# A change to a kernel

A Trainium2 kernel in Tile. Each change is traced through the code before it is run; then its result is given, and at the end why.

## The inputs

From the reference program:

~~~python
D_MODEL = 1024
BATCH = 1
SEQ = 256
DEPTH = 2
CHUNK = 64
SB_BLOCK = 128
EPS = 1e-6
GLA_HEADS = 4
GLA_HEAD_K = 64
GLA_HEAD_V = 128
GLA_DK = GLA_HEADS * GLA_HEAD_K
GLA_DV = GLA_HEADS * GLA_HEAD_V
GLA_GATE_RANK = 16
GLA_GATE_NORMALIZER = 16.0
SB_HEADS = 8
SB_HEAD_DIM = 64
SB_D = SB_HEADS * SB_HEAD_DIM
MIX_WIDTH = GLA_DV + SB_D
IN_WIDTH = 2 * GLA_DK + 2 * GLA_DV + GLA_GATE_RANK + 3 * SB_D
CONV_WIDTH = 31
D_FF = -(-8 * D_MODEL // (3 * 256)) * 256
N_EVEN = (DEPTH + 1) // 2
N_ODD = DEPTH // 2
DEPTH_2 = 1
GRID_W = 64
CTX_LEN = 256
MLA_HEADS = 4
MLA_Q_LORA = 256
MLA_KV_LORA = 128
MLA_NOPE = 128
MLA_ROPE = 64
MLA_V = 128
MLA_WIDTH = MLA_HEADS * MLA_V
ROPE_BASE = 10000.0
ATTN_BLOCK = 128
HG_HEADS = 4
HG_K = 128
HG_V = 64
HG_WIDTH = HG_HEADS * HG_V
HG_CHUNK = 64
FN_GROUPS = 4
FN_GROUP_DIM = 64
FN_WIDTH = FN_GROUPS * FN_GROUP_DIM
MIX_WIDTH_2 = MLA_WIDTH + HG_WIDTH + FN_WIDTH
FFN_HIDDEN = -(-8 * D_MODEL // (3 * 256)) * 256
O_CQ = 0
def setup_inputs(seed=0):
    out = dict(first_inputs(seed))
    for name, value in second_inputs(seed + 1).items():
        if name != "x":
            out[name + "_2"] = value
    return out
def setup_inputs(seed=0):
    import zlib
    import numpy as np
    out = dict(_drawn_inputs(seed))
    spreads = {}
    factors = {'hy_sb_q_norm': 4.834,
     'hy_sb_k_norm': 5.265,
     'cv_b_pw1': 5.537,
     'cv_b_dw': 2.832,
     'cv_ln_b': 5.964,
     'cv_b_pw2': 3.645,
     'ctx_2': 3.852,
     'b_mod_2': 2.721,
     'norm1_g_2': 8.0,
     'norm2_g_2': 16.706,
     'q_norm_g_2': 8.0,
     'kv_norm_g_2': 8.0,
     'hg_norm_g_2': 8.0}
    for name, (base, spread) in spreads.items():
        noise = np.random.default_rng([zlib.crc32(name.encode()), seed]).standard_normal(out[name].shape)
        drawn = base * np.exp(spread * noise) if base else spread * noise
        out[name] = __import__('jax').numpy.asarray(drawn.astype(out[name].dtype))
    for name, factor in factors.items():
        out[name] = (out[name] * factor).astype(out[name].dtype)
    return out
~~~

## The kernel

This version passes the check below. Parts that the changes do not touch are left out, as marked.

~~~python
import math
from contextlib import ExitStack
import numpy as np
import concourse.bass as bass
import concourse.tile as tile
from concourse import mybir
from concourse._compat import with_exitstack
F32 = mybir.dt.float32
F32R = mybir.dt.float32r
U8 = mybir.dt.uint8
AF = mybir.ActivationFunctionType
ALU = mybir.AluOpType
AX = mybir.AxisListType
PSUM = bass.MemoryType.PSUM
P = 128
T = 256
D = 1024
KT = 8
DFF = 2816
FT = DFF // P
EPS = 1e-6
LV = 7
WPRIO = 100
VEC = {}
# ... lines 25 to 32 left out
NVEC = _n
def table(entries):
    tab, n = {}, 0
    for name, w in entries:
        tab[name] = (n, w)
        n += w
    return tab, n
C1, NC1 = table((("ones", 128), ("ident", 128), ("bd64", 128)))
CL, NCL = table((("suf16", 128), ("ind16", 2), ("tri", 128), ("past", 128), ("nones", 128)))
CX, NCX = table((("sufs", 128), ("pres", 128)))
CM, NCM = table((("cm", 1792),))
CF, NCF = table((("cs64", 256), ("ct", 512), ("st", 512)))
CR, NCR = table((("cos", 256), ("sin", 256), ("perm", 128)))
CPE = (3, 4, 5, 6, 7)
NCV = 9 * 31 + 1 + 32 * len(CPE)
XW = T + 2
WARM = 11
RATE = 3
F0A, F0B = 1, 2
BESIDE = "hhkqh0h1h2hhhf3"
KO = (0, 1, 2, 6, 7, 4, 5, 3)
# ... lines 54 to 61 left out
    def put(name, a):
        for key, tab in (("c1", C1), ("cl", CL), ("cx", CX), ("cm", CM), ("cf", CF), ("cr", CR)):
            if name in tab:
                o, w = tab[name]
                c[key][:, o:o + w] = np.asarray(a).reshape(128, w)
# ... lines 67 to 77 left out
        half, slot = divmod(lv + 1, 4)
# ... lines 79 to 128 left out
def pack_b(w, order=None):
    k, n = w.shape
    kt = k // 128
    a = w.reshape(kt, 128, n // 128, 128).transpose(2, 1, 0, 3)
    if order is not None:
        a = a[np.asarray(order)]
    a = a.reshape(-1, 2, 128, kt * 128).transpose(0, 2, 1, 3)
    return np.ascontiguousarray(a.reshape(a.shape[0], 128, 2 * kt * 128))
def pack_a(w, nblk):
    k, n = w.shape
    kt = k // 128
    a = w.reshape(nblk, kt // nblk, 128, n).transpose(0, 2, 1, 3)
    return np.ascontiguousarray(a.reshape(nblk, 128, (kt // nblk) * n))
def pack_down(w):
    a = w.reshape(2, 11, 128, 8, 128).transpose(3, 0, 2, 1, 4)
    return np.ascontiguousarray(a.reshape(16, 128, 11 * 128))
def fm(a):
    return np.ascontiguousarray(a.T.reshape(8, 128, 256).transpose(1, 0, 2).reshape(128, 2048))
def layout(inp):
# ... lines 148 to 151 left out
    def pv(name, a):
        s, w = VEC[name]
        vec[:, s:s + w] = a.reshape(w, 128).T
# ... lines 155 to 210 left out
    o["w_hi"] = pack_a(w[:, 1984:2240], 1)
    o["w_hg"] = pack_b(w[:, 2240:2496])
    o["w_fn"] = pack_b(w[:, 2496:2752])
    wq = g["w_uq_2"][0].reshape(256, 4, 192)
# ... lines 215 to 221 left out
    o["w_o2"] = pack_b(g["w_out_2"][0])
    o["w_gu2"] = pack_b(g["w_gate_up_2"][0], [a for j in range(FT) for a in (j, FT + j)])
    o["w_dn2"] = pack_down(g["w_down_2"][0])
    return o
class Net:
    def __init__(self, ctx, tc, ap, out, stop=None):
        self.ctx, self.tc, self.nc, self.ap, self.out, self.stop = ctx, tc, tc.nc, ap, out, stop
        self.last_mm = {}
        self.act_cls, self.act_pre, self.act_ops = None, None, []
        self.n = 0
        self.paced, self.rate = [], 0
        self.lane, self.turn = None, {"a": 1, "s": 1}
    def name(self, s):
        self.n += 1
        return f"{s}_{self.n}"
    def t(self, pool, shape, tag, dt=F32, bufs=None):
        kw = {} if bufs is None else {"bufs": bufs}
        return pool.tile(list(shape), dt, tag=tag, name=self.name(tag), **kw)
    def ps(self, shape, tag="a"):
        lane = self.lane
        if lane is None:
            self.turn[tag] = lane = 1 - self.turn[tag]
        return self.t(self.pp, shape, f"{tag}{lane}")
    def mm(self, pt, out, lhsT, rhs, start, stop):
        self.last_prod = i = self.nc.tensor.matmul(out, lhsT, rhs, start=start, stop=stop)
        self.order(pt, i)
    def order(self, pt, i):
        key = id(pt)
        prev = self.last_mm.get(key)
        if prev is not None:
            self.after(i, prev[1])
        self.last_mm[key] = (pt, i)
    def tr(self, pt, out, in_):
        k = in_.shape[0]
        i = self.nc.tensor.transpose(out, in_, self.c1("ident")[:k, :k])
        self.order(pt, i)
    def mm3(self, pt, out, a, b, n, ks=None):
        for i, k in enumerate(ks or range(n)):
            ah, al = a(k)
            bh, bl = b(k)
            self.mm(pt, out, ah, bh, i == 0, False)
            self.mm(pt, out, ah, bl, False, False)
            self.mm(pt, out, al, bh, False, i == n - 1)
    def c1(self, name):
        o, w = C1[name]
        return self.c1t[:, o:o + w]
    def cl(self, name):
        o, w = CL[name]
        return self.clt[:, o:o + w]
    def cf(self, name):
        o, w = CF[name]
        return self.cft[:, o:o + w]
    def cr(self, name):
        o, w = CR[name]
        return self.crt[:, o:o + w]
    def v(self, name, j=0, n=1):
        o, w = VEC[name]
        return self.vec[:, o + j:o + j + n]
    def wblk(self, src, cuts=None, prio=WPRIO, after=None):
        f = src.shape[-1]
        with self.tc.high_priority(offset=prio):
            raw = self.t(self.wp, [P, 2048], "wraw", bufs=3)
            self.last_load = i = self.nc.sync.dma_start(out=raw[:, :f], in_=src)
            if after is not None:
                self.after(i, after)
            return self.cutsplit(raw, cuts or [f // 2, f // 2])
    def cutsplit(self, raw, cuts):
        nc = self.nc
        parts, o = [], 0
        for c in cuts:
            h = self.t(self.wp, [P, 1024], "wh", F32R, bufs=3)
            l = self.t(self.wp, [P, 1024], "wl", F32R, bufs=3)
            x = raw[:, o:o + c]
            self.last_hi = nc.scalar.activation(h[:, :c], x, AF.Copy)
            self.last_lo = i = nc.vector.tensor_tensor(l[:, :c], x, h[:, :c].bitcast(F32), op=ALU.subtract)
            parts.append((h, l))
            o += c
            self.pace(i)
        return parts
    def pace(self, i):
        for _ in range(self.rate):
            if not self.paced:
                return
            self.after(self.paced.pop(0)(), i)
    def act(self, out, in_, func, **kw):
        cls = {AF.Exp: "natural_log_exp_and_others", AF.Ln: "natural_log_exp_and_others",
               AF.Silu: "silu_and_others", AF.Sigmoid: "sigmoid_and_others"}[func]
        if self.act_cls != cls:
            p = self.nc.scalar.preload_act_table_set(cls)
            for q in self.act_ops:
                self.after(p, q)
            self.act_cls, self.act_pre, self.act_ops = cls, p, []
        i = self.nc.scalar.activation(out, in_, func, **kw)
        self.after(i, self.act_pre)
        self.act_ops.append(i)
        return i
    def after(self, i, prev):
        self.tc.add_manual_dep(
            i.ins, prev.ins.name,
            mybir.DependencyInfo(mybir.DependencyClass.NoSync, mybir.DependencyReason.DATA),
            reason="order")
    def xtiles(self):
        x = self.xset()
        return [(x[:, k, 0, 0:T], x[:, k, 1, 0:T]) for k in range(KT)]
    def xshift(self, j):
        nc = self.nc
        x = self.xset()
        sh = self.mod[:, j:j + KT].unsqueeze(2).to_broadcast([P, KT, 2])
        nc.scalar.activation(x[:, :, 0, T:XW], sh, AF.Copy)
        nc.vector.tensor_tensor(
            x[:, :, 1, T:XW], sh, x[:, :, 0, T:XW].bitcast(F32), op=ALU.subtract)
        return [[(x[:, k, 0, 0:n], x[:, k, 1, 0:n]) for k in range(KT)] for n in (T, XW)]
    def xset(self):
        x = self.t(self.xp, [P, 2 * KT * XW], "x", F32R)
        return x.rearrange("p (k i t) -> p k i t", k=KT, i=2)
    def col_b(self, w, kt, x, pt, out, ks=None):
        wh, wl = w
        self.mm3(pt, out, lambda k: (wh[:, k * P:(k + 1) * P], wl[:, k * P:(k + 1) * P]),
                 lambda k: x[k], kt, ks)
    def rows_a(self, parts, n, x, tt, pt, out):
        per = KT // len(parts)
        ts = slice(tt * P, (tt + 1) * P)
        self.mm3(pt, out, lambda k: (x[k][0][:, ts], x[k][1][:, ts]),
                 lambda k: tuple(w[:, (k % per) * n:(k % per + 1) * n] for w in parts[k // per]),
                 KT)
    def rstd(self, pt, n, scale, out=None):
        nc = self.nc
        v = self.t(self.tp, [P, 512], "rsv", bufs=1)
        y = self.t(self.tp, [P, 512], "rsy", bufs=1)
        u = self.t(self.tp, [P, 512], "rsu", bufs=1)
        v, y, u = v[:, :n], y[:, :n], u[:, :n]
        nc.vector.tensor_scalar(v, pt, scale, EPS, op0=ALU.mult, op1=ALU.add)
        self.act(u, v, AF.Ln)
        self.act(y, u, AF.Exp, scale=-0.5)
        nc.scalar.activation(u, y, AF.Square)
        nc.vector.tensor_tensor(u, u, v, op=ALU.mult)
        nc.vector.tensor_scalar(u, u, -0.5, 1.5, op0=ALU.mult, op1=ALU.add)
        out = y if out is None else out
        nc.vector.tensor_tensor(out, y, u, op=ALU.mult)
        return out
    def acc_sq(self, k, st, src=None, after=None, fold=True):
        nc = self.nc
        s = self.t(self.tp, [P, T], "sq", bufs=2)
        i = nc.scalar.activation(s, (src or self.h)[k], AF.Square)
        if after is not None:
            self.after(i, after)
        if k and (k < KT - 1 or fold):
            a = self.t(self.tp, [P, T], "sqa", bufs=2)
            nc.gpsimd.tensor_tensor(a, st["acc"][0], s, op=ALU.add)
            s = a
        st["acc"] = [s] if fold or k < KT - 1 else [st["acc"][0], s]
    def norm_rstd(self, st, copy=True):
        self.norm_power(st)
        return self.norm_spread(st, copy)
    def norm_power(self, st, behind=None, after=None):
        nc = self.nc
        sums = st.get("sums")
        if sums is None:
            sums = self.ps([P, 2], "s")
            acc = st["acc"]
            for tt in range(2):
                for a in acc:
                    self.mm(sums, sums[:, tt:tt + 1], a[:, tt * P:(tt + 1) * P], self.ones1,
                            a is acc[0], a is acc[-1])
                    if behind is not None:
                        self.after(self.last_prod, behind)
                        behind = None
        v = self.t(self.tp, [P, 4], "pw", bufs=2)
        i = nc.vector.tensor_scalar(v[:, 0:2], sums, 1.0 / D, EPS, op0=ALU.mult, op1=ALU.add)
        if after is not None:
            self.after(i, after)
        self.last_pow = nc.gpsimd.tensor_tensor(
            v[:, 2:4], v[:, 0:2], self.half.to_broadcast([P, 2]), op=ALU.pow)
        st["tok"] = v[:, 2:4]
    def norm_spread(self, st, copy=True, behind=None):
        nc = self.nc
        pt = self.ps([P, T], "s")
        for tt in range(2):
            self.mm(pt, pt[:, tt * P:(tt + 1) * P],
                    st["tok"][:, tt:tt + 1].to_broadcast([P, P]), self.c1("ident"), True, True)
            if tt == 0 and behind is not None:
                self.after(self.last_prod, behind)
        if not copy:
            return pt
        R = self.t(self.rp, [P, T], "rstd")
        nc.scalar.activation(R, pt, AF.Copy)
        return R
    def split_gain(self, k, gain, x):
        nc = self.nc
        nc.scalar.activation(x[k][0], self.h[k], AF.Copy, scale=gain)
        nc.vector.scalar_tensor_tensor(
            x[k][1], self.h[k], gain, x[k][0].bitcast(F32), op0=ALU.mult, op1=ALU.subtract)
    def setup(self):
        nc, tc, ctx = self.nc, self.tc, self.ctx
        e = ctx.enter_context
        self.cp = e(tc.tile_pool(name="const", bufs=1, reuse_waits="tile"))
        self.wp = e(tc.tile_pool(name="w", bufs=1, reuse_waits="tile"))
        self.xp = e(tc.tile_pool(name="x", bufs=2, reuse_waits="tile"))
        self.tp = e(tc.tile_pool(name="tmp", bufs=2, reuse_waits="tile"))
        self.rp = e(tc.tile_pool(name="rp", bufs=2, reuse_waits="tile"))
        self.pp = e(tc.tile_pool(name="ps", bufs=2, space=PSUM))
# ... lines 423 to 430 left out
        self.tri = self.t(self.cp, [P, 3 * P], "trir", F32R)
        ones = self.t(self.cp, [P, P], "ones")
        nc.vector.memset(ones, 1.0)
        pt = self.ps([P, P], "s")
# ... lines 435 to 438 left out
        self.ones, self.ones1 = ones, ones[:, 0:1]
# ... lines 440 to 450 left out
    def mixer0(self):
        nc, tc = self.nc, self.tc
        with ExitStack() as ctx:
            mp = ctx.enter_context(tc.tile_pool(name="m0", bufs=1, reuse_waits="tile"))
            t2 = ctx.enter_context(tc.tile_pool(name="m0t", bufs=2, reuse_waits="tile"))
# ... lines 456 to 460 left out
            def half(j, i):
                self.split_sb(self.first[:, (2 * j + i) * 512:(2 * j + i + 1) * 512],
                              [w[:, i * 512:(i + 1) * 512] for w in parts[j]])
# ... lines 464 to 473 left out
            with tc.tile_pool(name="sq0", bufs=1, reuse_waits="tile") as sp:
# ... lines 475 to 491 left out
            R = self.norm_spread(st)
# ... lines 493 to 630 left out
            S = {}
# ... lines 632 to 648 left out
            for dt in range(2):
# ... lines 650 to 662 left out
                nc.vector.scalar_tensor_tensor(
                    o, o, self.v("gla"), y, op0=ALU.mult, op1=ALU.mult)
                go.append(o)
            gr = []
            for b in range(2):
                sb_pair(2 + b)
                w = self.wblk(self.ap["w_gr"][b])
                for j in range(2):
                    pt = self.ps([P, T])
                    self.col_b(w[j], KT, x, pt, pt)
                    g = self.t(t2, [P, T], f"gr{j}")
                    nc.vector.tensor_tensor(g, pt, R, op=ALU.mult)
                    gr.append(g)
            for i, g in enumerate(gr):
                self.act(g, g, AF.Silu)
                nc.vector.tensor_tensor(
# ... lines 679 to 682 left out
            X = self.xtiles()
            for b in range(4):
                w = self.wblk(self.ap["w_o"][b])
                for j in range(2):
                    pt = self.ps([P, T])
                    self.col_b(w[j], KT, oX, pt, pt, (4, 5, 6, 7, 0, 1, 2, 3))
                    k = b * 2 + j
                    nc.vector.tensor_tensor(self.h[k], pt, self.h[k], op=ALU.add)
# ... lines 691 to 693 left out
    def split_ps(self, pt, x):
        nc = self.nc
        nc.scalar.activation(x[0], pt, AF.Copy)
        nc.vector.tensor_tensor(x[1], pt, x[0].bitcast(F32), op=ALU.subtract)
    def split_sb(self, a, x):
        nc = self.nc
        nc.scalar.activation(x[0], a, AF.Copy)
        nc.vector.tensor_tensor(x[1], a, x[0].bitcast(F32), op=ALU.subtract)
    def ffn(self, x, st, wgu, wdn, finish, fill=None, shift=False):
        nc, tc = self.nc, self.tc
        with ExitStack() as ctx:
            hp = ctx.enter_context(tc.tile_pool(name="hid", bufs=1, reuse_waits="tile"))
            hid = []
            for f in range(FT):
                w = self.wblk(self.ap[wgu][f])
                n = XW if shift else T
                pg = self.ps([P, n])
                self.col_b(w[0], KT, x, pg, pg)
                if f == 0:
                    self.norm_power(st, self.last_prod)
                pu = self.ps([P, n])
                self.col_b(w[1], KT, x, pu, pu)
                if f == 0:
                    R = self.norm_spread(st, behind=self.last_prod)
                g = self.t(self.tp, [P, T], "ffg", bufs=3)
                nc.vector.tensor_tensor(g, pg[:, 0:T], R, op=ALU.mult)
                if shift:
                    b = self.t(self.tp, [P, 2], "ffb", bufs=3)
                    nc.vector.tensor_copy(b[:, 0:1], pg[:, T:T + 1])
                    self.act(g, g, AF.Silu, bias=b[:, 0:1])
                    u = self.t(self.tp, [P, T], "ffy")
                    nc.vector.tensor_tensor(u, pu[:, 0:T], R, op=ALU.mult)
                    nc.vector.tensor_copy(b[:, 1:2], pu[:, T:T + 1])
                    nc.vector.scalar_tensor_tensor(
                        g, u, b[:, 1:2], g, op0=ALU.add, op1=ALU.mult)
                else:
                    self.act(g, g, AF.Silu)
                    nc.vector.tensor_tensor(g, g, pu, op=ALU.mult)
                hx = (self.t(hp, [P, T], f"hh{f}", F32R), self.t(hp, [P, T], f"hl{f}", F32R))
                self.split_sb(g, hx)
                hid.append(hx)
                if fill is not None:
                    fill(f)
            for k in range(KT):
                ws = []
                for i in range(2):
                    parts = self.wblk(self.ap[wdn][2 * k + i], [6 * P, 5 * P])
                    ws += [(parts[f // 6], f % 6) for f in range(11)]
                pt = self.ps([P, T])
                self.mm3(pt, pt,
                         lambda f: tuple(w[:, ws[f][1] * P:(ws[f][1] + 1) * P] for w in ws[f][0]),
                         lambda f: hid[f], FT)
                finish(k, pt, R)
                if fill is not None:
                    fill(FT + k)
    def ffn_first(self, x, st, l, nxt, fill=None):
        nc = self.nc
        st2 = {}
        if nxt:
            X = W = self.xtiles()
        else:
            X, W = self.xshift(0)
        def finish(k, pt, R):
            y = self.t(self.tp, [P, T], "ffy")
            nc.vector.tensor_tensor(y, pt, R, op=ALU.mult)
            nc.vector.tensor_tensor(self.h[k], self.h[k], y, op=ALU.add)
            self.split_gain(k, self.v(nxt, k) if nxt else self.G1[:, k:k + 1], X)
            self.acc_sq(k, st2)
        self.ffn(x, st, f"w_gu{l}", f"w_dn{l}", finish, fill)
        return W, st2
    def mixer1(self, x, st, keep):
        nc, tc = self.nc, self.tc
        with ExitStack() as ctx:
            mp = ctx.enter_context(tc.tile_pool(name="m1", bufs=1, reuse_waits="tile"))
            t2 = ctx.enter_context(tc.tile_pool(name="m1t", bufs=2, reuse_waits="tile"))
            dp = ctx.enter_context(tc.tile_pool(name="m1d", bufs=2, space=bass.MemoryType.DRAM))
            wdw, dmask = self.wcv[:, 0:8 * 31], self.wcv[:, 8 * 31:9 * 31 + 1]
            wdp = self.wcv[:, 9 * 31 + 1:NCV].rearrange("p (a b) -> p a b", b=32)
            cx = self.t(mp, [P, NCX], "cx")
            nc.gpsimd.dma_start(out=cx, in_=self.ap["cx"])
            nc.scalar.activation(self.tri[:, 0:2 * P], cx, AF.Copy)
            nc.scalar.activation(self.tri[:, 2 * P:], self.ones, AF.Copy)
            us = []
            self.rate = RATE
            late = []
            for c in range(KT):
                w = self.wblk(self.ap["w_pw1"][c])
                pa = self.ps([P, T])
                self.col_b(w[0], KT, x, pa, pa)
                if c == 0:
                    self.norm_power(st, self.last_prod)
                pb = self.ps([P, T])
                self.col_b(w[1], KT, x, pb, pb)
                if c == 0:
                    R = self.norm_spread(st, behind=self.last_prod)
                a = self.t(t2, [P, 2, T], "cva", bufs=1)
                nc.vector.tensor_tensor(a[:, 0, :], pa, R, op=ALU.mult)
                nc.vector.tensor_tensor(a[:, 1, :], pb, R, op=ALU.mult)
                self.act(a[:, 1, :], a[:, 1, :], AF.Sigmoid, bias=self.v("bpw1", 8 + c))
                u = self.t(t2, [P, 32 + T], "cvu") if c in CPE else self.t(mp, [P, 32 + T], f"cvu{c}")
                nc.gpsimd.memset(u[:, 0:30], 0.0)
                nc.gpsimd.memset(u[:, 30 + T:], 0.0)
                nc.vector.scalar_tensor_tensor(
                    u[:, 30:30 + T], a[:, 0, :], self.v("bpw1", c), a[:, 1, :],
                    op0=ALU.add, op1=ALU.mult)
                o = self.t(mp, [P, T], f"cvo{c}")
                us.append(o)
                while late:
                    late.pop(0)()
                if c in CPE:
                    late.append(self.conv_pe(c, u, o, wdp[:, CPE.index(c), :], dmask, t2, dp))
                else:
                    self.paced += self.conv_ve(c, u, o, wdw)
            pieces = self.ctx_rest = self.ctx_part(mp, keep)
            while late:
                late.pop(0)()
            next(pieces)
            while self.paced:
                self.paced.pop(0)()
            next(pieces)
            pmu = self.ps([P, T], "s")
            acc = us[CPE[0]]
            for c in CPE[1:-2] + tuple(c for c in range(KT) if c not in CPE) + CPE[-2:-1]:
                a = self.t(self.tp, [P, T], "sqa", bufs=2)
                nc.gpsimd.tensor_tensor(a, acc, us[c], op=ALU.add)
                acc = a
            self.mm(pmu, pmu, self.c1("ones"), acc, True, False)
            self.mm(pmu, pmu, self.c1("ones"), us[CPE[-1]], False, True)
            mu = self.t(mp, [P, T], "cmu")
            nc.scalar.activation(mu, pmu, AF.Copy, scale=1.0 / D)
            pv = self.ps([P, T], "s")
            for c in range(KT):
# ... lines 826 to 828 left out
                if 0 < c < 6:
                    a = self.t(self.tp, [P, T], "sqa", bufs=2)
                    nc.gpsimd.tensor_tensor(a, acc, sq, op=ALU.add)
                    sq = a
                acc = sq
                if c >= 5:
                    self.mm(pv, pv, self.c1("ones"), sq, c == 5, c == KT - 1)
            y = self.rstd(pv, T, 1.0 / D, self.t(mp, [P, T], "cvr"))
            xs = self.xtiles()
# ... lines 838 to 844 left out
            X = self.xtiles()
            for b in range(4):
                w = self.wblk(self.ap["w_pw2"][b])
                for j in range(2):
                    k = b * 2 + j
                    pt = self.ps([P, T])
                    self.col_b(w[j], KT, xs, pt, pt)
                    nc.vector.scalar_tensor_tensor(
                        self.h[k], pt, self.v("bpw2", k), self.h[k], op0=ALU.add, op1=ALU.add)
# ... lines 854 to 856 left out
    def conv_ve(self, c, u, o, wdw):
        nc = self.nc
        def tap(i):
            x, w = u[:, i:i + T], wdw[:, c * 31 + i:c * 31 + i + 1]
            if i == 0:
                return nc.vector.tensor_scalar(
                    o, x, w, self.v("bdw", c), op0=ALU.mult, op1=ALU.add)
            return nc.vector.scalar_tensor_tensor(o, x, w, o, op0=ALU.mult, op1=ALU.add)
        return [lambda i=i: tap(i) for i in range(31)]
# ... lines 866 to 877 left out
        def products():
            pt = self.ps([P, T], "s")
            for i in range(8):
                for q in range(4):
                    self.mm(pt, pt[q * 32:(q + 1) * 32, :], wd[:, q * 8 + i, :],
                            g[:, q, 4 * i:4 * i + T], i == 0, i == 7)
            nc.scalar.activation(o, pt, AF.Identity, bias=self.v("bdw", c))
        return products
    def mods(self, p, j0, j1, with_ctx):
# ... lines 887 to 894 left out
        raw = [None]
        def some(slot):
            left = {0: FT + 4, 16: FT + KT, 40: FT}[j0] - slot
            if left <= 0:
                return
            for j, i, m in todo[:1 if slot < FT else -(-len(todo) // left)]:
                todo.pop(0)
                if i == 0:
                    raw[0] = self.t(p, [P, D], "wm", bufs=2)
                    nc.sync.dma_start(out=raw[0], in_=self.ap["w_mod"][j])
                jk = raw[0] if i == n - 1 else self.t(p, [P, D], "mjunk", bufs=1)
                self.after(nc.vector.tensor_tensor_reduce(
                    jk, raw[0], cb[:, i, :], 1.0, 0.0, ALU.mult, ALU.add, m[:, j:j + 1]),
                    self.last_lo)
# ... lines 909 to 920 left out
    def modulated(self, src, R, G, sh, X=None, ks=range(KT)):
        nc = self.nc
        X = X or self.xtiles()
        for k in ks:
            n = self.t(self.tp, [P, T], "ffy")
            nc.vector.scalar_tensor_tensor(
                n, src[k], G[:, k:k + 1], R, op0=ALU.mult, op1=ALU.mult)
            nc.scalar.activation(X[k][0], n, AF.Identity, bias=sh[:, k:k + 1])
            nc.vector.scalar_tensor_tensor(
                X[k][1], n, sh[:, k:k + 1], X[k][0].bitcast(F32), op0=ALU.add, op1=ALU.subtract)
        return X
    def lower_bounds(self):
        nc = self.nc
        x = self.t(self.cp, [P, 3, 8], "lbx")
        nc.gpsimd.dma_start(out=x[:, 0], in_=self.ap["lbp"])
        self.tc.keep_in_program_order(
            nc.vector.tensor_tensor(x[:, 1], x[:, 0], x[:, 0], op=ALU.subtract))
        self.act(x[:, 1], x[:, 1], AF.Exp)
        nc.vector.reciprocal(x[:, 2], x[:, 1])
        nc.vector.tensor_tensor(x[:, 1], x[:, 1], x[:, 2], op=ALU.mult)
        nc.vector.tensor_tensor(x[:, 0], x[:, 1], x[:, 1], op=ALU.subtract)
        dp = self.ctx.enter_context(
            self.tc.tile_pool(name="lbd", bufs=1, space=bass.MemoryType.DRAM))
        self.lbd = self.t(dp, [P, 8], "lbd")
        nc.gpsimd.dma_start(out=self.lbd, in_=x[:, 0])
    def load_bounds(self, p, d):
        lb = self.t(p, [P, 512], f"lb{d}")
        row = self.lbd.rearrange("p a -> (p a)")[d * 512:(d + 1) * 512].unsqueeze(0)
        self.nc.gpsimd.dma_start(out=lb, in_=row.to_broadcast([P, 512]))
        return lb
    def gates(self, lb, k, la):
        nc = self.nc
        nc.vector.scalar_tensor_tensor(la, k, 1.0, lb, op0=ALU.subtract, op1=ALU.mult)
        nc.vector.tensor_tensor(la, k, la, op=ALU.subtract)
        nc.vector.tensor_scalar(k, la, -1.0, 1.0, op0=ALU.mult, op1=ALU.add)
        self.act(la, la, AF.Ln)
    def kdecayed(self, terms, k, out):
        nc = self.nc
        pt = self.ps([P, 512], "a")
        n = len(terms)
        for i, (tr, lh, ll) in enumerate(terms):
            m = self.tri[:, tr * P:(tr + 1) * P]
            self.mm(pt, pt, m, lh, i == 0, False)
            self.mm(pt, pt, m, ll, False, i == n - 1)
        e = self.t(self.tp, [P, 512], "kde", bufs=1)
        self.act(e, pt, AF.Exp)
        nc.vector.tensor_tensor(out, k, e, op=ALU.mult)
    def kv_raw(self, x, kpe, rope, ck):
        nc = self.nc
        w = self.wblk(self.ap["w_ck"][0])
        pt = self.ps([P, T])
        self.col_b(w[0], KT, x, pt, pt)
        nc.scalar.activation(ck, pt, AF.Copy)
        pt = self.ps([P, T])
        self.col_b(w[1], KT, x, pt, pt)
        if rope:
            self.rope(pt, kpe)
        else:
            nc.scalar.activation(kpe, pt, AF.Copy)
    def kv_norm(self, ck):
        nc = self.nc
        sq = self.t(self.tp, [P, T], "sq", bufs=2)
        nc.scalar.activation(sq, ck, AF.Square)
        p2 = self.ps([P, T], "s")
        self.mm(p2, p2, self.c1("ones"), sq, True, True)
        y = self.rstd(p2, T, 1.0 / P)
        nc.vector.scalar_tensor_tensor(ck, ck, self.v("kvg"), y, op0=ALU.mult, op1=ALU.mult)
        cx = (self.t(self.tp, [P, T], "ckh", F32R, bufs=1),
              self.t(self.tp, [P, T], "ckl", F32R, bufs=1))
        self.split_sb(ck, cx)
        return cx
    def kv_up(self, cx, kT, vt):
        nc = self.nc
        (wh, wl), = self.wblk(self.ap["w_ukv"][0], [1024])
        for h in range(4):
            pt = self.ps([P, T])
            self.mm3(pt, pt, lambda k: (wh[:, h * P:(h + 1) * P], wl[:, h * P:(h + 1) * P]),
                     lambda k: cx, 1)
            nc.scalar.activation(kT[:, h, :], pt, AF.Copy)
        for tt in range(2):
            pt = self.ps([P, 512])
            ts = slice(tt * P, (tt + 1) * P)
            self.mm3(pt, pt, lambda k: (cx[0][:, ts], cx[1][:, ts]),
                     lambda k: (wh[:, 512:1024], wl[:, 512:1024]), 1)
            nc.scalar.activation(vt[tt], pt, AF.Copy)
    def rope(self, pt, out):
        nc = self.nc
        a = self.t(self.tp, [P, T], "ffy")
        nc.scalar.activation(a, pt, AF.Copy)
        p2 = self.ps([P, T], "s")
        self.mm(p2, p2, self.cr("perm"), a, True, True)
        b = self.t(self.tp, [P, T], "ffg", bufs=3)
        nc.vector.tensor_tensor(b, p2, self.cr("sin"), op=ALU.mult)
        nc.vector.tensor_tensor(a, a, self.cr("cos"), op=ALU.mult)
        nc.vector.tensor_tensor(out, a, b, op=ALU.add)
    def logits(self, src, X, k, raw=False):
        wb = self.wblk(self.ap[src][0]) + self.wblk(self.ap[src][1])
        for tt in range(2):
            pt = self.ps([P, 512])
            self.rows_a(wb, 512, X, tt, pt, pt)
            if raw:
                self.nc.scalar.activation(k[tt], pt, AF.Copy)
            else:
                self.act(k[tt], pt, AF.Sigmoid)
    def hg_inputs(self, X, vi):
        w = self.wblk(self.ap["w_hi"][0])
        for tt in range(2):
            pt = self.ps([P, T])
            self.rows_a(w, 256, X, tt, pt, pt)
            self.nc.scalar.activation(vi[tt], pt, AF.Copy)
    def ctx_x(self, p, slot):
        nc = self.nc
        s0 = FT - KT
        if slot == s0:
            self.wcv = self.t(self.tp, [P, 512], "kde", bufs=1)[:, 0:NCV]
            nc.gpsimd.dma_start(out=self.wcv, in_=self.ap["w_cv"])
        if slot == s0 - 2:
            self.xcw = self.t(p, [P, 2048], "xc")
            nc.sync.dma_start(out=self.xcw, in_=self.ap["ctxT"])
            self.xc = [self.xcw[:, k * T:(k + 1) * T] for k in range(KT)]
            self.xst = {}
        if s0 <= slot < FT:
            self.acc_sq(slot - s0, self.xst, self.xc, self.last_hi)
        if slot == FT:
            self.lower_bounds()
            self.xcr = self.norm_rstd(self.xst)
        if slot == FT + 3:
            self.xct = self.xtiles()
        if FT + 3 <= slot < FT + 7:
            i = slot - FT - 3
            self.modulated(self.xc, self.xcr, self.Gc, self.cmod, self.xct, (2 * i, 2 * i + 1))
    def ctx_part(self, p, keep):
        X = self.xct
        vi = [self.t(keep, [P, 256], f"cvi{tt}") for tt in range(2)]
        lb = [self.load_bounds(keep, d) for d in range(2)]
        k = [[self.t(keep, [P, 512], f"cgk{d}{tt}") for tt in range(2)] for d in range(2)]
        ck = self.t(p, [P, T], "cck")
        self.kv_raw(X, self.kpec, False, ck)
        self.hg_inputs(X, vi)
        yield
        cx = self.kv_norm(ck)
        yield
        self.logits("w_hff", X, k[0], True)
        self.logits("w_hfb", X, k[1], True)
        yield
        for d in range(2):
            for tt in range(2):
                self.act(k[d][tt], k[d][tt], AF.Sigmoid)
        yield
        for d in range(2):
            lp = []
            for tt in range(2):
                la = self.t(self.tp, [P, 512], "rsv", bufs=1)
                self.gates(lb[d], k[d][tt], la)
                x = (self.t(keep, [P, 512], f"clh{tt}", F32R),
                     self.t(keep, [P, 512], f"cll{tt}", F32R))
                self.split_sb(la, x)
                lp.append(x)
            yield
            for tt in range(2):
                terms = [(d,) + lp[tt]]
                if tt == d:
                    terms.append((2,) + lp[1 - tt])
                self.kdecayed(terms, k[d][tt], k[d][tt])
            yield
            pt = self.ps([P, 256], "s")
            for h in range(4):
                for tt in range(2):
                    self.mm(pt, pt[:, h * 64:(h + 1) * 64], k[d][tt][:, h * P:(h + 1) * P],
                            vi[tt][:, h * 64:(h + 1) * 64], tt == 0, tt == 1)
            self.nc.vector.tensor_copy(self.s0[d], pt)
        yield
        self.kv_up(cx, self.kTc, self.vtc)
        yield
    def mixer2(self, X0, st):
        nc, tc = self.nc, self.tc
        with ExitStack() as ctx:
            def pool(name, bufs=1):
                return ctx.enter_context(tc.tile_pool(name=name, bufs=bufs, reuse_waits="tile"))
            p = self.bp = pool("b2")
            self.kT = self.t(p, [P, 4, T], "kT")
            self.kpe = self.t(p, [P, T], "kpe")
            self.vt = [self.t(p, [P, 512], f"vt{i}") for i in range(2)]
            both = [(d, tt) for d in range(2) for tt in range(2)]
            self.lf = {k: tuple(self.t(p, [P, 512], f"l{i}{k[0]}{k[1]}", F32R) for i in "hl")
                       for k in both}
            self.hk = [self.t(p, [P, 2, 4, P], f"hk{tt}") for tt in range(2)]
            self.vi = [self.t(p, [P, 256], f"xvi{tt}") for tt in range(2)]
            self.st = [self.t(p, [P, 256], f"st{d}") for d in range(2)]
            self.hqT = self.t(p, [P, 2, 4, P], "hqT")
            self.hgs = self.t(p, [P, 2, 2, P], "hgs")
            self.qn = self.t(p, [P, 4, T], "qn")
            self.qp = self.t(p, [P, 2, T], "qp")
            self.crt = self.t(p, [P, NCR], "cr")
            self.after(nc.gpsimd.dma_start(out=self.crt, in_=self.ap["cr"]), self.last_pow)
            ck = self.t(p, [P, T], "xck")
            cq = self.t(p, [P, 2, T], "xcq")
            zT = self.t(p, [P, 2, T], "xzT")
            mp = pool("lm")
            X = self.xtiles()
            with tc.tile_pool(name="gt", bufs=1, reuse_waits="tile") as gp:
                parts = self.hg_project(X0, st, X, gp)
                next(parts)
                self.kv_raw(X, self.kpe, True, ck)
                for w_, dst in (("w_cq", cq), ("w_fn", zT)):
                    w = self.wblk(self.ap[w_][0])
                    for j in range(2):
                        pt = self.ps([P, T])
                        self.col_b(w[j], KT, X, pt, pt)
                        nc.scalar.activation(dst[:, j, :], pt, AF.Copy)
                cx = self.kv_norm(ck)
                next(parts)
            oX = self.xtiles()
# ... lines 1134 to 1137 left out
            beside = {
                "k": lambda: self.kv_up(cx, self.kT, self.vt),
                "q": lambda: self.queries(cqx),
                "f": lambda: self.fourier(zT, oX),
            }
            for do in BESIDE:
                if do == "h":
                    self.lane = 1
                    next(pieces)
                else:
                    self.lane = 0
                    if do in beside:
                        beside[do]()
                    else:
                        self.attend(t2, int(do), oX[int(do)])
            self.lane = None
            return self.mix_out2(oX)
    def hg_project(self, X0, st, X, gp):
        nc = self.nc
        lb = [self.load_bounds(gp, d) for d in range(2)]
        ks = []
        todo = [(0, 1), (2, 3), (4, 5), (6, 7)]
        dst = [self.hqT[:, :, h, :] for h in range(4)] + [self.hgs[:, :, j, :] for j in range(2)]
        wait = []
        def finish(pt, out, R):
            g = self.t(self.tp, [P, T], "ffg", bufs=3)
            nc.vector.tensor_tensor(g, pt[:, 0:T], R, op=ALU.mult)
            c = self.t(self.tp, [P, 2], "ffb", bufs=3)
            nc.vector.tensor_copy(c[:, 0:1], pt[:, T:T + 1])
            self.act(out, g.rearrange("p (a b) -> p a b", a=2), AF.Silu, bias=c[:, 0:1])
            if todo:
                self.modulated(self.h, R, self.G1, self.mod, X, todo.pop(0))
        for i in range(6):
            if i % 2 == 0:
                w = self.wblk(self.ap["w_hq"][i // 2] if i < 4 else self.ap["w_hg"][0])
            pt = self.ps([P, XW])
            self.col_b(w[i % 2], KT, X0, pt, pt)
            wait.append((pt, dst[i]))
            if i == 0:
                self.norm_power(st, self.last_prod)
                continue
            if i == 1:
                R = self.norm_spread(st, behind=self.last_prod)
            while wait:
                finish(*wait.pop(0), R)
        for d, src in ((0, "w_hff"), (1, "w_hfb")):
            k = [self.t(gp, [P, 512], f"xgk{d}{tt}") for tt in range(2)]
            self.logits(src, X, k)
            ks.append(k)
        self.hg_inputs(X, self.vi)
        tot = {}
        for d in range(2):
            for tt in range(2):
                if tt == d:
                    tot[d] = la = self.t(gp, [P, 512], f"la{d}")
                else:
                    la = self.t(self.tp, [P, 512], ("rsv", "rsu")[d], bufs=1)
                self.gates(lb[d], ks[d][tt], la)
                self.split_sb(la, self.lf[d, tt])
        yield
        for d in range(2):
            for tt in range(2):
                pk = self.ps([P, 512], "a")
                for h in range(4):
                    self.tr(pk, pk[:, h * P:(h + 1) * P], ks[d][tt][:, h * P:(h + 1) * P])
                nc.scalar.activation(
                    self.hk[tt][:, d].rearrange("p a b -> p (a b)"), pk, AF.Copy)
        for d in range(2):
            pt = self.ps([P, 4], "s")
            for h in range(4):
                self.mm(pt, pt[:, h:h + 1], tot[d][:, h * P:(h + 1) * P], self.ones1, True, True)
            dec = self.t(gp, [P, 4], "dec")
            self.act(dec, pt, AF.Exp)
            k = ks[d][d]
            self.kdecayed([(d,) + self.lf[d, d]], k, k)
            pt = self.ps([P, 256], "s")
# ... lines 1214 to 1222 left out
    def queries_norm(self, cq, p):
        nc = self.nc
        pt = self.ps([P, T], "s")
        for j in range(2):
            sq = self.t(self.tp, [P, T], "sq", bufs=2)
            nc.scalar.activation(sq, cq[:, j, :], AF.Square)
            self.mm(pt, pt, self.c1("ones"), sq, j == 0, j == 1)
        y = self.rstd(pt, T, 1.0 / 256)
        cqx = []
# ... lines 1232 to 1239 left out
    def queries(self, cqx):
        nc = self.nc
        wq = self.wblk(self.ap["w_uq"][0])
        for c in range(6):
            pt = self.ps([P, T])
            self.mm3(pt, pt, lambda k: tuple(w[:, c * P:(c + 1) * P] for w in wq[k]),
                     lambda k: cqx[k], 2)
            if c < 4:
                nc.scalar.activation(self.qn[:, c, :], pt, AF.Copy)
            else:
                self.rope(pt, self.qp[:, c - 4, :])
# ... lines 1251 to 1280 left out
    def mix_out2(self, oX):
        nc = self.nc
        st = {}
        X, W = self.xshift(24)
        for b in range(4):
            w = self.wblk(self.ap["w_o2"][b])
            for j in range(2):
                k = b * 2 + j
                pt = self.ps([P, T])
                self.col_b(w[j], KT, oX, pt, pt, KO)
                nc.vector.scalar_tensor_tensor(
                    self.h[k], pt, self.mod[:, 16 + k:17 + k], self.h[k],
                    op0=ALU.mult, op1=ALU.add)
                self.split_gain(k, self.G2[:, k:k + 1], X)
                self.acc_sq(k, st)
        return W, st
# ... lines 1297 to 1324 left out
    def hgrn(self, mp, ep, oX):
# ... lines 1326 to 1338 left out
        for tt in range(2):
            q = self.hqT[:, tt]
            k = self.hk[tt]
            for hp in range(2):
                h2 = slice(hp * 2, hp * 2 + 2)
                S = self.t(ep, [P, 2, P], "S", bufs=2)
# ... lines 1345 to 1414 left out
        ks = bass.AP(k.tensor, k.offset + hp * 2 * P, kd)
# ... lines 1416 to 1425 left out
        pt = self.ps([P, 2, P], "s")
# ... lines 1427 to 1430 left out
    def ffn2(self, X, st):
        nc = self.nc
        st2 = {}
        def finish(k, pt, R):
            nc.vector.scalar_tensor_tensor(
                self.h[k], pt, self.mod[:, 40 + k:41 + k], self.h[k], op0=ALU.mult, op1=ALU.add)
            self.acc_sq(k, st2, fold=False)
            nc.scalar.activation(self.h[k], self.h[k], AF.Copy, scale=self.v("fing", k))
        with self.tc.tile_pool(name="mods2", bufs=1, reuse_waits="tile") as p:
            self.ffn(X, st, "w_gu2", "w_dn2", finish,
                     lambda f: self.fill_mods(p, f, 40, 48, False), True)
        R = self.norm_rstd(st2, False)
# ... lines 1443 to 1448 left out
    def dump(self):
        for k in range(KT):
            self.nc.sync.dma_start(out=self.out[:, k * T:(k + 1) * T], in_=self.h[k])
    def run(self):
        tc = self.tc
        self.setup()
        X, st = self.mixer0()
        if self.stop == "m0":
            return self.dump()
        with tc.tile_pool(name="mods0", bufs=1, reuse_waits="tile") as p:
# ... lines 1459 to 1462 left out
        with tc.tile_pool(name="keep", bufs=1, reuse_waits="tile") as keep:
# ... lines 1464 to 1466 left out
            with tc.tile_pool(name="mods1", bufs=1, reuse_waits="tile") as p:
# ... lines 1468 to 1471 left out
        X, st = self.mixer2(X, st)
# ... lines 1473 to 1475 left out
    def fill_mods(self, p, f, j0, j1, with_ctx):
        f0 = {0: F0A, 16: F0B, 40: 4}[j0]
        if f == f0:
            self.some_mods = self.mods(p, j0, j1, with_ctx)
        if f >= f0:
            self.some_mods(f)
@with_exitstack
def network(ctx, tc, ap, out, stop=None):
    Net(ctx, tc, ap, out, stop).run()
def kernel(**inputs):
# ... lines 1486 to 1491 left out
    for name, a in layout(inputs).items():
        arrays[f"in_{name}"] = a
        ap[name] = nc.dram_tensor(
            f"in_{name}", a.shape, _mybir.dt.from_np(a.dtype), kind="ExternalInput").ap()
    out = nc.dram_tensor("out", (P, KT * T), F32, kind="ExternalOutput").ap()
# ... lines 1497 to 1502 left out
~~~

## The check

Each version is built for the chip and then run in the instruction-level simulator with its race detector on. The run must end, and the outputs must be finite and agree with the reference within bounds. A version can fail by a data race, a semaphore race, a deadlock, NaN or inf, wrong values, a read of memory that it has not written, or a refusal by the build. The simulator fills memory that was never written with NaN and refuses most reads of bytes that still belong to an earlier tile. Tile gives a tile its slot at its first write; tiles of one tag take their slots in the order in which the code first writes them, while other ready work may be reordered; a deadlock over slots is found when the kernel is built.

## Change 1, to the kernel above

~~~diff
--- before.py
+++ after.py
@@ -256,12 +256,13 @@
         i = self.nc.tensor.transpose(out, in_, self.c1("ident")[:k, :k])
         self.order(pt, i)
     def mm3(self, pt, out, a, b, n, ks=None):
-        for i, k in enumerate(ks or range(n)):
+        ks = list(ks or range(n))
+        for i, k in enumerate(ks):
             ah, al = a(k)
             bh, bl = b(k)
-            self.mm(pt, out, ah, bh, i == 0, False)
+            self.mm(pt, out, ah, bh, i == 0 and k != n - 1, False)
             self.mm(pt, out, ah, bl, False, False)
-            self.mm(pt, out, al, bh, False, i == n - 1)
+            self.mm(pt, out, al, bh, False, i == len(ks) - 1 and (len(ks) == n or k == n - 1))
     def c1(self, name):
         o, w = C1[name]
         return self.c1t[:, o:o + w]
@@ -338,6 +339,18 @@
         wh, wl = w
         self.mm3(pt, out, lambda k: (wh[:, k * P:(k + 1) * P], wl[:, k * P:(k + 1) * P]),
                  lambda k: x[k], kt, ks)
+    def first_pair(self, w, x, st, n):
+        pts = []
+        for ks in (range(KT - 1), (KT - 1,)):
+            for j in range(2):
+                if len(pts) < 2:
+                    pts.append(self.ps([P, n]))
+                pt, (wh, wl) = pts[j], w[j]
+                self.mm3(pt, pt, lambda k: (wh[:, k * P:(k + 1) * P], wl[:, k * P:(k + 1) * P]),
+                         lambda k: x[k], KT, ks)
+            if len(ks) > 1:
+                self.norm_power(st, self.last_prod)
+        return pts, self.norm_spread(st, behind=self.last_prod)
     def rows_a(self, parts, n, x, tt, pt, out):
         per = KT // len(parts)
         ts = slice(tt * P, (tt + 1) * P)
@@ -707,14 +720,13 @@
             for f in range(FT):
                 w = self.wblk(self.ap[wgu][f])
                 n = XW if shift else T
-                pg = self.ps([P, n])
-                self.col_b(w[0], KT, x, pg, pg)
                 if f == 0:
-                    self.norm_power(st, self.last_prod)
-                pu = self.ps([P, n])
-                self.col_b(w[1], KT, x, pu, pu)
-                if f == 0:
-                    R = self.norm_spread(st, behind=self.last_prod)
+                    (pg, pu), R = self.first_pair(w, x, st, n)
+                else:
+                    pg = self.ps([P, n])
+                    self.col_b(w[0], KT, x, pg, pg)
+                    pu = self.ps([P, n])
+                    self.col_b(w[1], KT, x, pu, pu)
                 g = self.t(self.tp, [P, T], "ffg", bufs=3)
                 nc.vector.tensor_tensor(g, pg[:, 0:T], R, op=ALU.mult)
                 if shift:
@@ -770,22 +782,19 @@
             wdw, dmask = self.wcv[:, 0:8 * 31], self.wcv[:, 8 * 31:9 * 31 + 1]
             wdp = self.wcv[:, 9 * 31 + 1:NCV].rearrange("p (a b) -> p a b", b=32)
             cx = self.t(mp, [P, NCX], "cx")
-            nc.gpsimd.dma_start(out=cx, in_=self.ap["cx"])
-            nc.scalar.activation(self.tri[:, 0:2 * P], cx, AF.Copy)
-            nc.scalar.activation(self.tri[:, 2 * P:], self.ones, AF.Copy)
             us = []
             self.rate = RATE
             late = []
             for c in range(KT):
                 w = self.wblk(self.ap["w_pw1"][c])
-                pa = self.ps([P, T])
-                self.col_b(w[0], KT, x, pa, pa)
                 if c == 0:
-                    self.norm_power(st, self.last_prod)
-                pb = self.ps([P, T])
-                self.col_b(w[1], KT, x, pb, pb)
-                if c == 0:
-                    R = self.norm_spread(st, behind=self.last_prod)
+                    (pa, pb), R = self.first_pair(w, x, st, T)
+                    self.after(nc.gpsimd.dma_start(out=cx, in_=self.ap["cx"]), self.last_pow)
+                else:
+                    pa = self.ps([P, T])
+                    self.col_b(w[0], KT, x, pa, pa)
+                    pb = self.ps([P, T])
+                    self.col_b(w[1], KT, x, pb, pb)
                 a = self.t(t2, [P, 2, T], "cva", bufs=1)
                 nc.vector.tensor_tensor(a[:, 0, :], pa, R, op=ALU.mult)
                 nc.vector.tensor_tensor(a[:, 1, :], pb, R, op=ALU.mult)
@@ -807,6 +816,8 @@
             pieces = self.ctx_rest = self.ctx_part(mp, keep)
             while late:
                 late.pop(0)()
+            nc.scalar.activation(self.tri[:, 0:2 * P], cx, AF.Copy)
+            nc.scalar.activation(self.tri[:, 2 * P:], self.ones, AF.Copy)
             next(pieces)
             while self.paced:
                 self.paced.pop(0)()
@@ -946,7 +957,8 @@
     def load_bounds(self, p, d):
         lb = self.t(p, [P, 512], f"lb{d}")
         row = self.lbd.rearrange("p a -> (p a)")[d * 512:(d + 1) * 512].unsqueeze(0)
-        self.nc.gpsimd.dma_start(out=lb, in_=row.to_broadcast([P, 512]))
+        i = self.nc.gpsimd.dma_start(out=lb, in_=row.to_broadcast([P, 512]))
+        self.after(i, self.last_pow)
         return lb
     def gates(self, lb, k, la):
         nc = self.nc
@@ -1043,7 +1055,9 @@
             self.acc_sq(slot - s0, self.xst, self.xc, self.last_hi)
         if slot == FT:
             self.lower_bounds()
-            self.xcr = self.norm_rstd(self.xst)
+            self.norm_power(self.xst, self.last_prod)
+        if slot == FT + 1:
+            self.xcr = self.norm_spread(self.xst, behind=self.last_prod)
         if slot == FT + 3:
             self.xct = self.xtiles()
         if FT + 3 <= slot < FT + 7:
@@ -1112,7 +1126,6 @@
             self.qn = self.t(p, [P, 4, T], "qn")
             self.qp = self.t(p, [P, 2, T], "qp")
             self.crt = self.t(p, [P, NCR], "cr")
-            self.after(nc.gpsimd.dma_start(out=self.crt, in_=self.ap["cr"]), self.last_pow)
             ck = self.t(p, [P, T], "xck")
             cq = self.t(p, [P, 2, T], "xcq")
             zT = self.t(p, [P, 2, T], "xzT")
@@ -1154,11 +1167,9 @@
             return self.mix_out2(oX)
     def hg_project(self, X0, st, X, gp):
         nc = self.nc
-        lb = [self.load_bounds(gp, d) for d in range(2)]
         ks = []
         todo = [(0, 1), (2, 3), (4, 5), (6, 7)]
         dst = [self.hqT[:, :, h, :] for h in range(4)] + [self.hgs[:, :, j, :] for j in range(2)]
-        wait = []
         def finish(pt, out, R):
             g = self.t(self.tp, [P, T], "ffg", bufs=3)
             nc.vector.tensor_tensor(g, pt[:, 0:T], R, op=ALU.mult)
@@ -1167,19 +1178,19 @@
             self.act(out, g.rearrange("p (a b) -> p a b", a=2), AF.Silu, bias=c[:, 0:1])
             if todo:
                 self.modulated(self.h, R, self.G1, self.mod, X, todo.pop(0))
-        for i in range(6):
-            if i % 2 == 0:
-                w = self.wblk(self.ap["w_hq"][i // 2] if i < 4 else self.ap["w_hg"][0])
-            pt = self.ps([P, XW])
-            self.col_b(w[i % 2], KT, X0, pt, pt)
-            wait.append((pt, dst[i]))
-            if i == 0:
-                self.norm_power(st, self.last_prod)
-                continue
-            if i == 1:
-                R = self.norm_spread(st, behind=self.last_prod)
-            while wait:
-                finish(*wait.pop(0), R)
+        for b in range(3):
+            w = self.wblk(self.ap["w_hq"][b] if b < 2 else self.ap["w_hg"][0])
+            if b == 0:
+                pts, R = self.first_pair(w, X0, st, XW)
+                self.after(nc.gpsimd.dma_start(out=self.crt, in_=self.ap["cr"]), self.last_pow)
+                lb = [self.load_bounds(gp, d) for d in range(2)]
+            for j in range(2):
+                if b:
+                    pt = self.ps([P, XW])
+                    self.col_b(w[j], KT, X0, pt, pt)
+                else:
+                    pt = pts[j]
+                finish(pt, dst[b * 2 + j], R)
         for d, src in ((0, "w_hff"), (1, "w_hfb")):
             k = [self.t(gp, [P, 512], f"xgk{d}{tt}") for tt in range(2)]
             self.logits(src, X, k)
~~~

### Trace

1. The diff, hunk by hunk.
 - `mm3`: `start` becomes `i == 0 and k != n - 1`, and `stop` uses `len(ks)`. This touches every PSUM group built by it.
 - `first_pair`: new; two tag-`a` tiles, K tiles 0..6 of both, then K tile 7 of both, with `norm_power` between and `norm_spread` after.
 - `ffn`, `mixer1`: the first block uses `first_pair`. The `cx` DMA moves behind `last_pow`, and the two `self.tri` copies move past the conv loop.
 - `load_bounds`: a no-sync edge to `last_pow`.
 - `ctx_x`: `norm_rstd` is split into `norm_power` at slot FT and `norm_spread` at FT+1.
 - `mixer2`, `hg_project`: the `crt` and `lb` DMAs move after `first_pair`, and the six-column loop becomes three blocks of two.

2. Flags inside `first_pair`, n = 8. First visit, ks = range(7): i = 0, k = 0 gives start = True. In the middle, i = 3 gives no start. At the last, i = 6, k = 6, `len(ks)` is 7 and not 8, and k is not 7, so stop = False. Second visit, ks = (7,): i = 0, k = 7 gives start = False, and stop = (0 == 0) and k == 7, True. Each bank therefore sees one start, 24 products and one stop. The two groups interleave. Do they share a bank? `pts` holds two separate tiles and PSUM is padded to a bank per tile, so one start cannot clear the other's bits. `order(pt, i)` chains the products of each tile. Closed.

3. Slots: with `lane` None, `ps` alternates a1 and a0, two buffers each. Two open tag-`a` tiles fit. `norm_power` and `norm_spread` take tag `s`, also alternating, so no `a` slot is awaited. The second visit waits for x[7], which earlier work writes, not for anything behind these products. `norm_power` needs `st["acc"]`, also from earlier work. No cycle appears in the printed lines.

4. Flags for the other callers of `mm3`.
 - `rows_a` and plain `col_b` (n = 8, ks None): k = 0 starts, i = 7 stops.
 - `col_b` with (4,5,6,7,0,1,2,3): the first k is 4, not 7, start True; the last i = 7 with `len(ks) == n`, stop True.
 - `KO` = (0,1,2,6,7,4,5,3): first k is 0, start True.
 - Down projection, n = FT = 22: k = 0 starts, i = 21 stops.
 - `queries`, n = 2: k = 0, n - 1 = 1, start True.
 - `kv_up`, n = 1: `ks = list(None or range(1))` = [0]. Here i = 0 and k = 0, while n - 1 = 0, so `k != n - 1` is False and start = False.
 The suspicion falls on the last case.

5. `kv_up` is run by hand. For h = 0: `pt = self.ps([P, T])`, then three products ah·bh, ah·bl, al·bh, with start False, False, False and stop on the third. No other line starts this bank: `kv_up` has no memset of `pt` and no other `mm` into it. The same holds for h = 1, 2, 3, and for tt = 0, 1 with `[P, 512]` tiles. All six groups of each call lack a start, and the call is made twice, from `ctx_part` into `self.kTc, self.vtc` and from `beside["k"]` into `self.kT, self.vt`.

6. What do such products do? The Trainium skill's PSUM page states that a matmul without the first-matmul flag adds where the written bit is set and overwrites where it is clear, and that VectorE and ScalarE reads or writes do not alter the bits. Are the bits clear by luck? The tag-`a` banks have been used by earlier products: in `ctx_part`, just before, by `kdecayed` with 512 columns, and by `logits` and the pw1 groups. Those groups' first products clear and then set bits on every column they write, at least 256 columns here. A slot passing to a new tile is no TensorE instruction and clears nothing. So for the `[P, T]` tiles columns 0..255 have bits set, and the products add onto an older group's totals. After a 512-column user the `[P, 512]` tiles add across their full width.

7. Size of the error: the old totals are whole projection or gate sums, not rounding residue. `kT` takes `pt` by an ACT copy, and `vt` likewise, so keys and values of both the context and the sequence hold the true product plus unrelated data. These feed the attention, whose outputs go into `oX` and the `w_o2` projection. Can it be NaN? The stale contents are outputs of earlier products that the passing kernel consumed as finite, so sums remain finite. Is it a refused read instead? The ACT copy reads bytes that the new tile's own products wrote; the only touch of old bytes is the accumulation, which the PSUM written bits govern. A refusal of that accumulation is a lesser possibility.

8. `cx` and `tri` in `mixer1`. The `cx` DMA is issued after `norm_power` set `last_pow`; both are on gpsimd. The `tri` copies are traced after the DMA and before `next(pieces)`, and `kdecayed`, the printed reader of `self.tri` there, comes several `next` calls later. Tracked tile dependencies order DMA, copy and matmul. Conv bodies are partly left out, but the printed parts do not use `tri`. Closed.

9. `ctx_x`: at slot FT, `norm_power(self.xst, ...)` reads `acc` before further `sqa` rotations matter; `st["tok"]` sits in `pw` (two buffers) until FT+1. `self.xcr` is first used at FT+3 in `modulated`. The writer precedes the reader.

10. `hg_project`: `crt` is written during the first `next(parts)`, before `kv_raw(..., True, ...)` calls `rope` and reads cos, sin and perm. `lb` is written in block 0 and read by `gates` after the logits. Destinations `dst[b * 2 + j]` run 0..5, each once. `finish` uses `R` after `first_pair` returns it. `load_bounds` in `ctx_part` finds `last_pow` already set by several `norm_power` calls. New operands are the same kinds as before.

11. Forecast: pairing, DMA moves and the context norm close. The one-tile case of `mm3` loses its start on every schedule, so `kv_up` adds onto earlier PSUM contents. The expected failure is finite but wrong outputs; a reported read of an earlier tile's bytes is second.

Verdict before the run: it gives wrong values (chance of passing: 3 in 100).

### Result

The version read memory that it had not written, or went out of bounds.

~~~text
RuntimeError: Attempt to read data for psum tensor a1_1319_7976 (id: 234) accessed memory that's potentially conflicting with
  - a1_1283_7754 (line 239, id: 229)
~~~

## Trying a fix

Step 4 found the lost start of the one-tile case, and step 5 its six groups per kv_up call. Tile a1_1319_7976 (id 234) is likely such a group, accumulating onto bytes still owned by a1_1283_7754 (line 239, id 229). A complete ks must start; only first_pair's second visit must not.

~~~diff
--- before.py
+++ after.py
@@ -261,5 +261,5 @@
             ah, al = a(k)
             bh, bl = b(k)
-            self.mm(pt, out, ah, bh, i == 0 and k != n - 1, False)
+            self.mm(pt, out, ah, bh, i == 0 and (len(ks) == n or k != n - 1), False)
             self.mm(pt, out, ah, bl, False, False)
             self.mm(pt, out, al, bh, False, i == len(ks) - 1 and (len(ks) == n or k == n - 1))
~~~

With n = 1, len(ks) == n gives start = True, so kv_up overwrites its new tile. Every full list starts as in the passing kernel. In first_pair, seven tiles start at k = 0 and the single k = 7 continues without start. No tile, slot or edge is added. The remaining risk is a second fault in the moved DMAs, the tri copies or the split context norm; their printed order of writers and readers holds. Chance of passing: 90 in 100.

The patched version passed the check.

The run confirms that `start` for a complete `ks` was the whole failure in the simulator; the patched version was not run on a chip. The patch cures the fault: each `kv_up` group starts again, and the second visit of `first_pair` still continues its bank. It adds no order and gives up no part of the change. The printed callers of `mm3` show no other place to mend.

## Why change 1 failed

The deciding rule is the PSUM page's: the written bits belong to the bank, and a new tile in a reused slot does not clear them. Before the change `i == 0` alone set the start, so every group cleared its own bits, one with a single K tile included.

Of the two printed calls, the tag `a1` points to the `kv_up` of `ctx_part`: the call in `beside` runs under `self.lane = 0` and takes `a0`. The message does not name the caller, and parts of the code are left out, so this is inferred. A chip would be harmed, since keys and values would carry an old group's sums (not run).

The trace in hindsight. Steps 4 to 6 reached the cause; step 7 misjudged how it shows. It said "A refusal of that accumulation is a lesser possibility", although the check's text says that the simulator refuses most reads of bytes that still belong to an earlier tile. An add onto an older group's totals under a new tile is such a read, so the refusal comes before any wrong number reaches an output. The forecast in step 11 and the verdict repeat the error by naming finite wrong outputs first.

Step 2, with its 24 products per bank in `first_pair`, holds. The patched version passed with one condition changed, so the check found no second fault behind the first.

To carry over. When a change derives the start flag of a PSUM group from the contraction index, run it for the caller with a single K tile and for every order of indices that a caller passes. Where no start is left in a reused slot and the written bits are still set, expect the simulator to refuse the add as a read of the earlier tile's bytes before any values are compared.
